# A change to a kernel

A Trainium2 kernel in raw Bass. Each change is traced through the code before it is run; then its result is given, and at the end why.

## The inputs

From the reference program:

~~~python
D_MODEL = 1024
BATCH = 1
SEQ = 512
DEPTH = 2
HEAD_DIM = 64
N_HEADS = 16
D_MIX = N_HEADS * HEAD_DIM
N_HEADS_A = 8
N_KV_A = 2
WINDOW = 128
N_HEADS_B = 4
MOBA_BLOCK = 256
MOBA_TOPK = 3
N_HEADS_C = 4
C_KV_LATENT = 128
N_IDX_HEADS = 4
IDX_DIM = 64
DSA_TOPK = 256
D_FF = 2816
N_BUCKETS = 32
MAX_DISTANCE = 128
RMS_EPS = 1e-6
Q_BLOCK = 128
A_Q = N_HEADS_A * HEAD_DIM
A_KV = N_KV_A * HEAD_DIM
B_QKV = N_HEADS_B * HEAD_DIM
C_Q = N_HEADS_C * HEAD_DIM
C_QIDX = N_IDX_HEADS * IDX_DIM
COL_SIZES = (A_Q, A_KV, A_KV, B_QKV, B_QKV, B_QKV, C_Q, C_KV_LATENT, C_QIDX, IDX_DIM, N_IDX_HEADS)
D_IN = A_Q + 2 * A_KV + 3 * B_QKV + C_Q + C_KV_LATENT + C_QIDX + IDX_DIM + N_IDX_HEADS
GRID_W = 64
CTX_LEN = 256
A_HEADS = 8
A_KV_HEADS = 2
A_WINDOW = 128
A_BLOCK = 128
B_HEADS = 8
NA_ROWS = 8
NA_COLS = 16
QA_W = A_HEADS * HEAD_DIM
KVA_W = A_KV_HEADS * HEAD_DIM
QKVB_W = B_HEADS * HEAD_DIM
EVEN_IN = QA_W + 2 * KVA_W + 3 * QKVB_W
EVEN_OUT = (A_HEADS + B_HEADS) * HEAD_DIM
def setup_inputs(seed=0):
    out = dict(first_inputs(seed))
    for name, value in second_inputs(seed + 1).items():
        if name != "x":
            out[name + "_2"] = value
    return out
def setup_inputs(seed=0):
    import zlib
    import numpy as np
    out = dict(_drawn_inputs(seed))
    spreads = {}
    factors = {'attn_sinks': 8.0,
     'kv_norm_c': 4.72,
     'norm_mix_2': 6.447,
     'a_q_norm_2': 8.0,
     'a_k_norm_2': 8.0,
     'a_sink_2': 8.0,
     'b_q_norm_2': 8.0,
     'b_k_norm_2': 8.0,
     'b_rpb_2': 8.0,
     'o_qa_norm_2': 8.0,
     'o_kva_norm_2': 6.425,
     'o_qn_nope_2': 8.0,
     'o_qn_rope_2': 8.0,
     'o_kn_nope_2': 8.0,
     'o_kn_rope_2': 8.0}
    for name, (base, spread) in spreads.items():
        noise = np.random.default_rng([zlib.crc32(name.encode()), seed]).standard_normal(out[name].shape)
        drawn = base * np.exp(spread * noise) if base else spread * noise
        out[name] = jnp.asarray(drawn.astype(out[name].dtype))
    for name, factor in factors.items():
        out[name] = (out[name] * factor).astype(out[name].dtype)
    return out
~~~

## The kernel

This version passes the check below. Parts that the changes do not touch are left out, as marked.

~~~python
from contextlib import ExitStack
import numpy as np
import concourse.bass as bass
from concourse import mybir
F32 = mybir.dt.float32
F32R = mybir.dt.float32r
ACT = mybir.ActivationFunctionType
ALU = mybir.AluOpType
AX = mybir.AxisListType.X
D = 1024
KC = D // 128
T = 512
CT = 256
NQ = T // 128
# ... lines 15 to 33 left out
def program(nc, io):
    top = ExitStack()
    uid = [0]
    def name(base):
        uid[0] += 1
        return f"{base}_{uid[0]}"
    def sb(ctx, base, shape, dt=F32):
        return ctx.enter_context(nc.sbuf_tensor(name(base), shape, dt))
    with top:
        ps = top.enter_context(nc.psum_tensor("ps", [128, 8, 512], F32))
        X = sb(top, "x", [128, KC, T])
        ident = sb(top, "ident", [128, 128])
        ones = sb(top, "ones", [128, 128])
        head_ones = sb(top, "head_ones", [128, 128])
        eps = sb(top, "eps", [128, 1])
# ... lines 49 to 58 stand in the diff
        near_bias = nc.dram_tensor("near_bias", [8, 128, 896], F32, kind="Internal").ap()
        class Sems:
            def __init__(self):
                self.ctx = ExitStack()
                self.all = []
            def __call__(self, base):
                s = self.ctx.enter_context(nc.semaphore(name(base)))
# ... lines 66 to 80 left out
        def vec(key, n=KC, at=0):
            a = io["vec_at"][key] + at
            return vecs[:, a:a + n]
        class Stream:
            def __init__(self, ctx, S, tiles, n_raw, n_hl, total=None):
                self.tiles, self.n_raw, self.n_hl = tiles, n_raw, n_hl
                self.total = total or tiles.shape[0]
                self.raw = sb(ctx, "w_raw", [128, n_raw, 1024])
                self.hi = sb(ctx, "w_hi", [128, n_hl, 1024], F32R)
                self.lo = sb(ctx, "w_lo", [128, n_hl, 1024], F32R)
                self.landed = [S("w_landed") for _ in range(n_raw)]
                self.hi_done, self.lo_done, self.used = S("w_hi_done"), S("w_lo_done"), S("w_used")
            def load(self, sp, base=0):
                R = self.n_raw
                rounds, rest = divmod(self.total, R)
                def fetch(r, n):
                    at = base + n
                    src = self.tiles[at] if isinstance(at, int) else \
                        self.tiles[bass.ds(at, 1)].rearrange("a p n -> (a p) n")
                    sp.dma_start(self.raw[:, r, :], src).then_inc(self.landed[r], 16)
# ... lines 101 to 110 left out
            def split_hi(self, act, n, i=0, step=0):
# ... lines 112 to 114 left out
                act.wait_ge(self.landed[n % R], 16 * (n // R + 1) + i * (16 * step // R))
                if n >= H:
                    act.wait_ge(self.used, n - H + 1 + i * step)
                act.activation(self.hi[:, n % H, :], self.raw[:, n % R, :], ACT.Copy).then_inc(self.hi_done, 1)
            def split_lo(self, dve, n, i=0, step=0):
                if n >= self.total:
                    return
                dve.wait_ge(self.hi_done, n + 1 + i * step)
# ... lines 123 to 128 left out
            def ready(self, pe, n, i=0, step=0):
                pe.wait_ge(self.lo_done, n + 1 + i * step)
# ... lines 131 to 140 left out
        class Norm:
            def __init__(self, S, tmp, src, n, gain, shift, out, bank=7, nk=KC):
                self.src, self.n, self.gain, self.shift, self.out, self.bank = src, n, gain, shift, out, bank
                self.nk, self.tmp = nk, tmp
                self.sq_done, self.sum_done, self.root_done, self.inv_done = S("sq"), S("sum"), S("root"), S("inv")
                self.scaled, self.hi_done, self.lo_done = S("scaled"), S("norm_hi"), S("norm_lo")
# ... lines 147 to 175 left out
            def vector(self, dve):
                inv, h = self.tmp["inv"], self.tmp["h"]
                def scale(c):
                    dve.scalar_tensor_tensor(out=h[:, c % 3, 0:self.n], in0=self.src(c), scalar=self.gain(c),
                                             in1=inv[:, 0:self.n], op0=ALU.mult, op1=ALU.mult
                                             ).then_inc(self.scaled, 1)
                def rest(c):
# ... lines 183 to 186 left out
                    else:
                        m = dve.scalar_tensor_tensor(out=self.out(1, c), in0=h[:, c % 3, 0:self.n],
                                                     scalar=self.shift(c), in1=hi, op0=ALU.add, op1=ALU.subtract)
# ... lines 190 to 194 left out
                        dve.wait_ge(self.lo_done, c - 2)
                    scale(c)
                    rest(c - 1)
# ... lines 198 to 205 stand in the diff
                if buffers:
                    self.mid, self.val, self.hi, self.lo = buffers.mid, buffers.val, buffers.hi, buffers.lo
                else:
                    self.mid = [sb(ctx, "mid", [128, 2, s["n"]]) for s in streams]
                    self.val = [sb(ctx, "val", [128, 2, s["n"]]) for s in streams]
                    self.hi = [sb(ctx, "a_hi", [128, 4, s["n"]], F32R) for s in streams]
                    self.lo = [sb(ctx, "a_lo", [128, 4, s["n"]], F32R) for s in streams]
                self.mid_done, self.val_done = S("mid"), S("val")
                self.hi_done, self.lo_done = S("a_hi"), S("a_lo")
                self.down_done, self.x_done = S("down"), S("x_done")
# ... lines 216 to 223 left out
            def run(self, eng, up, down):
# ... lines 225 to 231 left out
                with eng.Fori(1, 1 + left) as i:
# ... lines 233 to 239 left out
            def tensor(self, pe, h_ready):
                st = self.st
                def up(c, i, u):
                    step = u * self.per
                    for k in range(self.up):
                        n = self.up_tile(c, k)
                        j = k // 2 if self.swiglu else k
# ... lines 247 to 258 left out
                def down(c, i, u):
                    step = u * self.per
# ... lines 261 to 279 left out
            def down_bank(self, o, s):
                return 4 + o % 4 if len(self.streams) == 1 else 4 + 2 * (o % 2) + s
            def scalar(self, act):
                st = self.st
                def up(c, i, u):
                    step = u * self.per
                    for k in range(self.up):
                        n = self.up_tile(c, k)
                        st.split_hi(act, n + st.n_hl, i, step)
                        if self.swiglu and k % 2 == 0:
                            continue
                        j = k // 2 if self.swiglu else k
                        act.wait_ge(st.used, n + 1 + i * step)
                        if c >= 1:
                            act.wait_ge(self.val_done, self.vals(c - 1, j) + i * (2 * u))
                        for s, stream in enumerate(self.streams):
                            bank = self.up_bank(j, 0 if self.swiglu else s)
                            m = act.activation(self.mid[s][:, j, :], ps[:, bank, 0:stream["n"]],
                                               ACT.Silu if self.swiglu else ACT.Relu)
                        m.then_inc(self.mid_done, 1)
                        act.wait_ge(self.val_done, self.vals(c, j) + i * (2 * u))
                        for s, stream in enumerate(self.streams):
# ... lines 302 to 307 left out
            def vector(self, dve):
                st = self.st
                def rest(c, j, i, u):
                    dve.wait_ge(self.hi_done, self.vals(c, j) + i * (2 * u))
                    for s, stream in enumerate(self.streams):
# ... lines 313 to 315 left out
                    m.then_inc(self.lo_done, 1)
                def up(c, i, u):
                    step = u * self.per
# ... lines 319 to 324 stand in the diff
                        dve.wait_ge(self.mid_done, self.vals(c, j) + i * (2 * u))
                        if c >= 1:
                            dve.wait_ge(self.lo_done, self.vals(c - 1, j) + i * (2 * u))
                        for s, stream in enumerate(self.streams):
                            other = ps[:, self.up_bank(j, 1), 0:stream["n"]] if self.swiglu else self.mid[s][:, j, :]
                            m = dve.tensor_tensor(self.val[s][:, j, :], self.mid[s][:, j, :], other, ALU.mult)
# ... lines 331 to 333 left out
                def down(c, i, u):
                    step = u * self.per
                    for g in range(2):
                        n = self.down_tile(c, g)
                        for q in range(4):
                            if q < 3:
                                dve.wait_ge(self.down_done, 3 * (2 * c + g) + q + 1 + i * (6 * u))
                            else:
                                dve.wait_ge(st.used, n + 1 + i * step)
                            o = 4 * g + q
                            for s, stream in enumerate(self.streams):
                                m = dve.scalar_tensor_tensor(
                                    out=stream["x"][:, o, :], in0=ps[:, self.down_bank(8 * c + o, s), 0:stream["n"]],
                                    scalar=self.gains(s, o), in1=stream["x"][:, o, :], op0=ALU.mult, op1=ALU.add)
# ... lines 348 to 350 left out
                        st.split_lo(dve, n + st.n_hl, i, step)
# ... lines 352 to 354 left out
        class Project:
            def __init__(self, S, st, first, streams, gains):
                self.st, self.n0, self.streams, self.gains = st, first, streams, gains
                self.x_done = S("proj_x")
            def tensor(self, pe, o_ready):
                o_ready(pe)
                for g in range(2):
                    for p in range(4):
                        n = self.n0 + 4 * g + p
                        self.st.ready(pe, n)
                        if g == 1 and p == 0 and len(self.streams) > 1:
# ... lines 366 to 398 left out
        class Attention:
            def __init__(self, S, tmp, units, groups, turns, q_wide=None):
                self.units, self.groups, self.turns, self.tmp, self.q_wide = units, groups, turns, tmp, q_wide
                self.q_zero, self.q_ready = S("q_zero"), S("q_ready")
                self.scored, self.biased, self.piece_done, self.exped = S("scored"), S("biased"), S("piece"), S("exped")
                self.turned, self.by_act, self.by_dve, self.pv_done = S("turned"), S("pt_act"), S("pt_dve"), S("pv")
                self.arg_done, self.sink_done, self.den_done, self.inv_done = S("arg"), S("sink"), S("den"), S("inv")
                self.out_done = S("o_norm")
                self.chunk_turned, self.chunk_hi, self.chunk_lo = S("ot"), S("ot_hi"), S("ot_lo")
                self.tgroups = []
                self.t_end = []
                self.act_n, self.dve_n = [0], [0]
                for u, unit in enumerate(units):
                    nb = len(unit["v"])
                    for b in range(0, nb, 4):
                        self.tgroups.append((u, b, min(4, nb - b)))
                    self.t_end.append(len(self.tgroups))
                self.pieces = []
                n = 0
                for unit in units:
                    self.pieces.append(n)
                    n += len(unit["keys"]) - 1
                self.sinks_before = [sum(g["minus_sinks"] is not None for g in groups[:k]) for k in range(len(groups) + 1)]
                self.turn_at, self.turn_n = {}, {}
                n = 0
                for g in sorted(turns):
                    self.turn_at[min(8 * g + 8, len(units) - 1)] = g
                    self.turn_n[g] = n
                    n += len(turns[g]) // 4
                self.turn_total = n
# ... lines 429 to 435 left out
            def tensor(self, pe, ready):
# ... lines 437 to 461 left out
                def turn_probabilities(u):
                    pe.wait_ge(self.exped, u + 1)
                    for t in self.range_of(u):
                        _, b, nb = self.tgroups[t]
# ... lines 466 to 504 left out
            def scalar(self, act, ready=None):
                tmp, units = self.tmp, self.units
                def exp(u):
# ... lines 508 to 513 left out
                    act.activation(tmp["s"][:, u % 2, 0:n], tmp["s"][:, u % 2, 0:n], ACT.Exp,
                                   bias=tmp["nm"][:, u % 16:u % 16 + 1], scale=-1.0,
                                   accum_out=tmp["sums"][:, u % 16:u % 16 + 1]).then_inc(self.exped, 1)
# ... lines 517 to 549 left out
            def vector(self, dve, before_unit=None, ready=None):
# ... lines 551 to 580 left out
                def normalise(g):
                    r = 8 * (g % 2)
                    sums, inv = tmp["sums"][:, r:r + 8], tmp["inv"][:, r:r + 8]
                    dve.wait_ge(self.exped, 8 * g + 8)
                    if self.groups[g]["minus_sinks"] is not None:
                        dve.wait_ge(self.sink_done, self.sinks_before[g] + 1)
                        dve.tensor_tensor(tmp["den"][:, :], sums, tmp["es"][:, :], ALU.add).then_inc(self.den_done, 1)
                        dve.wait_ge(self.den_done, self.sinks_before[g] + 1)
                        sums = tmp["den"][:, :]
                    dve.reciprocal(inv, sums).then_inc(self.inv_done, 1)
# ... lines 591 to 629 left out
        class HeadTiles:
            def __init__(self, S, work, st, items, rot=None, cos=None, sin=None):
                self.items, self.st, self.w, self.rot, self.cos, self.sin = items, st, work, rot, cos, sin
                self.projected, self.sq_done, self.raw_done, self.sum_done = S("proj"), S("hsq"), S("raw"), S("hsum")
                self.root_done, self.inv_done, self.t_done = S("hroot"), S("hinv"), S("ht")
                self.rotated, self.cos_done, self.sin_done, self.out_done = S("rot"), S("cos"), S("sin"), S("hout")
                self.norms = [sum(not x["plain"] for x in items[:k]) for k in range(len(items) + 1)]
                self.parts = [sum(not x["tiles"] for x in items[:k]) for k in range(len(items) + 1)]
                self.ropes = [sum(x["rope"] for x in items[:k]) for k in range(len(items) + 1)]
# ... lines 639 to 702 left out
            def vector(self, dve):
                items, w = self.items, self.w
                for i in range(len(items) + 2):
# ... lines 706 to 708 left out
                    if 1 <= i <= len(items) and not items[i - 1]["plain"]:
# ... lines 710 to 713 left out
                        if it["rope"]:
                            if k >= 1 and self.ropes[k - 1]:
                                dve.wait_ge(self.out_done, self.ropes[k - 1])
                            dve.scalar_tensor_tensor(out=w["t"][:, self.norms[k] % 2, 0:n], in0=w["raw"][:, self.norms[k] % 2, 0:n],
                                                     scalar=it["gain"], in1=w["inv"][:, 0:n], op0=ALU.mult,
                                                     op1=ALU.mult).then_inc(self.t_done, 1)
# ... lines 720 to 725 left out
                    if 2 <= i and items[i - 2]["rope"]:
# ... lines 727 to 731 left out
                        dve.tensor_tensor(w["cos"][:, :], t[:, 0:512], self.cos, ALU.mult).then_inc(self.cos_done, 1)
# ... lines 733 to 748 left out
        def setup():
            S = Sems()
            with ExitStack() as ctx:
# ... lines 752 to 754 left out
                cond = sb(ctx, "cond", [2, D])
# ... lines 756 to 758 left out
                with nc.Block(no_gpsimd_drain=True) as block:
                    @block.sync
                    def _(sp):
                        for dst, src in ((ident, "ident"), (ones, "ones"), (head_ones, "head_ones"), (vecs, "vecs"),
                                         (tab, "bias_table"), (hot, "bucket_lines"), (cond, "cond")):
                            sp.dma_start(dst[:], io[src]).then_inc(small, 16)
                        sp.dma_start(X[:], io["x"]).then_inc(loaded, 16)
# ... lines 766 to 771 left out
                        sp.dma_start(silu_cond, cond[:]).then_inc(line_out, 16)
# ... lines 773 to 775 left out
                    def _(act):
                        act.wait_ge(small, 112)
                        act.activation(cond[:], cond[:], ACT.Silu).then_inc(cond_done, 1)
                    @block.tensor
                    def _(pe):
# ... lines 781 to 787 left out
                    def _(dve):
# ... lines 789 to 795 left out
        def conditioning(CX):
            S = Sems()
            with ExitStack() as ctx:
# ... lines 799 to 801 left out
                with nc.Block(no_gpsimd_drain=True) as block:
                    @block.sync
                    def _(sp):
                        sp.dma_start(CX[:], io["ctx"]).then_inc(ctx_in, 16)
                        sp.wait_ge(ctx_in, 16)
                    @block.scalar
                    def _(act):
# ... lines 809 to 818 left out
                    def _(pe):
# ... lines 820 to 824 left out
                    def _(dve):
                        for layer in range(DEPTH):
                            b = vec(f"ada_b{layer}", 48).rearrange("p (k s) -> p k s", s=1).broadcast_to([128, 48, 2])
                            dve.tensor_tensor(mod[:, layer], mod[:, layer], b, ALU.add).then_inc(summed, 1)
                        dve.wait_ge(summed, DEPTH)
                        for layer in range(DEPTH):
                            for half, key, at in ((0, "norm_mix", 8), (1, "norm_mlp", 32)):
                                gain = vec(f"{key}{layer}").rearrange("p (k s) -> p k s", s=1).broadcast_to([128, KC, 2])
                                dve.scalar_tensor_tensor(out=mod_x[:, layer, half], in0=mod[:, layer, at:at + 8, :],
                                                         scalar=1.0, in1=gain, op0=ALU.add, op1=ALU.mult
                                                         ).then_inc(summed, 1)
                        dve.wait_ge(inv_done, 1)
                        for c in range(KC):
                            dve.scalar_tensor_tensor(out=X[:, c, :], in0=X[:, c, :], scalar=vec("final_norm", 1, c),
                                                     in1=inv[:, :], op0=ALU.mult, op1=ALU.mult)
                S.close()
        def first_block():
            with ExitStack() as ctx:
# ... lines 843 to 855 left out
                VC, QI, KI = sb(ctx, "vc", [128, NQ, 64]), sb(ctx, "q_idx", [128, 2, T]), sb(ctx, "k_idx", [128, T])
                WI = sb(ctx, "w_idx", [128, NQ, 4])
                work = sb(ctx, "topk", [128, 1152])
                best = sb(ctx, "best8", [128, 8])
                scratch = sb(ctx, "scratch", [128, 8, 512])
                first_layers(ctx, shared, Hh, Hl, near, far, lv, upc, nsink, tri, QA, KD, VA, QB, KB, VB, QC, CKV, KCc, VC,
                             QI, KI, WI, work, best, scratch)
        def first_layers(ctx, shared, Hh, Hl, near, far, lv, upc, nsink, tri, QA, KD, VA, QB, KB, VB, QC, CKV, KCc, VC,
                         QI, KI, WI, work, best, scratch):
# ... lines 865 to 875 stand in the diff
            at = attention_temps(ctx, scratch[:, 0:2, :], scratch[:, 2:4, :])
            stream = {"n": T, "h": (Hh, Hl), "x": X}
            small, vecs_in = S("small"), S("vecs_in")
# ... lines 879 to 883 left out
            mlp_a = Mlp(ctx, S, st, 0, [stream], True, lambda s, o: 0.5)
            mlp_b = Mlp(ctx, S, st, n_f2, [stream], True, lambda s, o: 0.5, mlp_a)
            proj = Project(S, st, n_out, [stream], lambda s, o: None)
            order = [("T", [(QI[:, 0, :], 0, 128, 1.0)]), ("T", [(QI[:, 1, :], 0, 128, 1.0)]),
# ... lines 888 to 934 left out
            def topk_rounds():
                state = {"n": 0, "sem": 3}
                def one(dve):
# ... lines 938 to 943 left out
                    dve.max(best[:, :], work[:, a:e]).then_inc(topk, 1)
                    dve.wait_ge(topk, state["sem"] + 1)
                    dve.match_replace(work[:, a:e], best[:, :], work[:, a:e], -3e38).then_inc(topk, 1)
                    state["sem"] += 2
                    if r == TOPK_ROUNDS - 1:
                        dve.wait_ge(topk, state["sem"])
                        dve.tensor_scalar(work[:, a:e], work[:, a:e], -2e38, BIG, ALU.is_gt, ALU.mult
                                          ).then_inc(sel_done, 1)
# ... lines 952 to 958 stand in the diff
                        sp.dma_start(lv[:], io["layer_vecs"][bass.ds(layer, 1)].rearrange("a p n -> (a p) n")
                                     ).then_inc(vecs_in, 16)
# ... lines 961 to 1000 stand in the diff
                            def fetch(j):
                                pool.dma_start(raw[:, j % 2, :], io["near"][bass.ds(layer * 4 + j, 1)]
                                               .rearrange("a p n -> (a p) n")).then_inc(near_read[j % 2], 16)
# ... lines 1004 to 1014 stand in the diff
                                                   ).then_inc(near_step, 1)
                                pool.wait_ge(near_step, j + 1)
                                pool.dma_start(near_bias[bass.ds(layer * 4 + j, 1)].rearrange("a p n -> (a p) n"),
# ... lines 1018 to 1026 stand in the diff
                                last = [v for v, kk in comb_of.items() if kk == k - 2][0]
                                pool.wait_ge(att.biased, last + 1)
                            if k == 0:
                                pool.wait_ge(small, 64)
                            pool.wait_ge(sel_done, qb)
                            a, e = spans[qb]
# ... lines 1033 to 1039 stand in the diff
                        mlp_a.tensor(pe, lambda eng, s, c: eng.wait_ge(norms[0].lo_done, c + 1))
                        norms[1].tensor(pe)
                        def index_scores():
                            pe.wait_ge(evac, 3)
                            for n, (qb, i) in enumerate((q, i) for q in range(1, NQ) for i in range(4)):
# ... lines 1045 to 1048 left out
                                pe.matmul(ps[:, 4 + n % 2, 0:nk], QI[r, i // 2, 128 * qb:128 * qb + 128], KI[r, 0:nk],
# ... lines 1050 to 1060 left out
                        for j, (kind, dst) in enumerate(order):
# ... lines 1062 to 1100 left out
                        mlp_b.tensor(pe, lambda eng, s, c: eng.wait_ge(norms[2].lo_done, c + 1))
                    @block.scalar
                    def _(act):
                        st.start(st.split_hi, act)
                        norms[0].scalar(act)
                        act.dma_start(upc[:], io["w_kv_up"][bass.ds(layer, 1)].rearrange("a p n -> (a p) n")
                                      ).then_inc(small, 16)
                        head = 128 * 640
                        act.dma_start(near[:], bass.AP(bias_rows.tensor, 383, [[639, 128], [head, 8], [1, 256]])
                                      ).then_inc(small, 16)
                        act.dma_start(far[:], bass.AP(bias_rows.tensor, 8 * head + 127, [[639, 128], [head, 8], [1, 512]])
                                      ).then_inc(small, 16)
# ... lines 1113 to 1119 stand in the diff
                            act.wait_ge(st.used, n + 1)
                            if kind == "V":
                                m = act.activation(dst, ps[:, j % 4, :].rearrange("p (q n) -> p q n", n=128), ACT.Copy)
# ... lines 1123 to 1128 left out
                            if j == IDX_AFTER:
                                for i, (qb, _) in enumerate((q, i) for q in range(1, NQ) for i in range(4)):
# ... lines 1131 to 1151 left out
                        att.scalar(act, lambda eng: eng.wait_ge(evac, N_IN1))
                        proj.scalar(act)
                        norms[2].scalar(act, proj.x_ready)
# ... lines 1155 to 1171 stand in the diff
                        for j in range(N_IN1):
                            st.split_lo(dve, n_mix + j + st.n_hl)
                            if j == IDX_AFTER:
                                n = 0
                                for qb in range(1, NQ):
                                    a, e = spans[qb]
                                    for i in range(4):
                                        dve.wait_ge(relu_done, n + 1)
                                        w = WI[:, qb, i:i + 1]
                                        if i == 0:
                                            m = dve.tensor_scalar(work[:, a:e], relu[:, n % 2, 0:e - a], w, None, ALU.mult)
                                        else:
                                            dve.wait_ge(acc_done, n)
                                            m = dve.scalar_tensor_tensor(out=work[:, a:e], in0=relu[:, n % 2, 0:e - a],
                                                                         scalar=w, in1=work[:, a:e], op0=ALU.mult,
                                                                         op1=ALU.add)
# ... lines 1188 to 1190 left out
                                    dve.tensor_tensor(work[:, e - 128:e], work[:, e - 128:e], tri[:, :], ALU.add
                                                      ).then_inc(topk, 1)
                            if j > IDX_AFTER:
                                for _ in range(4):
                                    rounds(dve)
                            if j == CKV_AFTER + 1:
                                dve.wait_ge(ckv_inv, 1)
                                dve.scalar_tensor_tensor(out=CKV[:, :], in0=CKV[:, :], scalar=lv[:, 24:25], in1=relu[:, 0, :],
                                                         op0=ALU.mult, op1=ALU.mult).then_inc(ckv_n, 1)
# ... lines 1200 to 1204 left out
                            if u in comb_of:
                                eng.wait_ge(comb_done, comb_of[u] + 1)
                        att.vector(dve, combined)
# ... lines 1208 to 1214 stand in the diff
            return (lambda c: mod_x[:, layer, half, c, s:s + 1]), (lambda c: mod[:, layer, 24 * half + c, s:s + 1])
        def gate(layer, half):
            return lambda s, o: mod[:, layer, 24 * half + 16 + o, s:s + 1]
        def even_layer(CX):
            S = Sems()
            N2 = T + CT
            with ExitStack() as ctx:
# ... lines 1222 to 1231 left out
                nsink, gains = sb(ctx, "minus_sinks", [128, 8]), sb(ctx, "gains", [128, 4])
                st = Stream(ctx, S, io["w_even"], 3, 2)
# ... lines 1234 to 1248 left out
                for s, stream in enumerate(xs):
# ... lines 1250 to 1358 left out
                with nc.Block() as block:
                    @block.sync
                    def _(sp):
                        for dst, src in ((window, "window"), (cos, "cos"), (sin, "sin"), (rot, "rotation")):
                            sp.dma_start(dst[:], io[src]).then_inc(small, 16)
                        st.load(sp)
                    @block.gpsimd
                    def _(pool):
# ... lines 1367 to 1374 left out
                    def _(pe):
# ... lines 1376 to 1383 left out
                    def _(act):
# ... lines 1385 to 1391 left out
                    def _(dve):
                        st.start(st.split_lo, dve)
                        dve.memset(zeros[:, :], 0.0).then_inc(prepared, 1)
                        dve.tensor_scalar(nsink[:, :], vec("a_sink", 8), -1.0, None, ALU.mult).then_inc(prepared, 1)
                        for j, (key, scale) in enumerate((("a_q_norm", -0.125), ("a_k_norm", 1.0),
                                                          ("b_q_norm", -0.125), ("b_k_norm", 1.0))):
                            dve.tensor_scalar(gains[:, j:j + 1], vec(key, 1), scale, None, ALU.mult).then_inc(prepared, 1)
# ... lines 1399 to 1410 left out
        def mlp_layer(layer, CX):
            S = Sems()
            with ExitStack() as ctx:
# ... lines 1414 to 1427 left out
                with nc.Block(no_gpsimd_drain=True) as block:
                    @block.sync
                    def _(sp):
                        st.load(sp, layer * MLP_TILES)
                    @block.tensor
                    def _(pe):
# ... lines 1434 to 1439 left out
                    def _(act):
# ... lines 1441 to 1445 left out
                    def _(dve):
# ... lines 1447 to 1451 left out
        def odd_layer(CX):
            S = Sems()
            N2 = T + CT
            with ExitStack() as ctx:
# ... lines 1456 to 1569 left out
                with nc.Block(no_gpsimd_drain=True) as block:
                    @block.sync
                    def _(sp):
                        for dst, src in ((cos, "mla_cos"), (sin, "mla_sin"), (rot, "mla_rotation"),
                                         (mla_ones, "mla_ones")):
                            sp.dma_start(dst[:], io[src]).then_inc(small, 16)
                        st.load(sp)
                    @block.tensor
                    def _(pe):
# ... lines 1579 to 1600 left out
                    def _(act):
# ... lines 1602 to 1616 left out
                    def _(dve):
# ... lines 1618 to 1636 left out
        def store():
            S = Sems()
            with nc.Block(no_gpsimd_drain=True) as block:
                stored = S("stored")
                @block.sync
                def _(sp):
                    sp.dma_start(io["out"], X[:]).then_inc(stored, 16)
                    sp.wait_ge(stored, 16)
# ... lines 1645 to 1660 left out
def _rope(width, rows_of_heads, first):
    half = width // 4
# ... lines 1663 to 1666 left out
    for base in rows_of_heads:
# ... lines 1668 to 1726 left out
def _lay_out(i):
# ... lines 1728 to 1731 left out
    first = []
# ... lines 1733 to 1779 left out
    at, where = 0, {}
# ... lines 1781 to 1786 left out
def kernel(**inputs):
# ... lines 1788 to 1791 left out
    io, arrays = {"vec_at": where}, {}
    for k, v in tensors.items():
        arrays[f"in_{k}"] = np.ascontiguousarray(v)
        io[k] = nc.dram_tensor(f"in_{k}", v.shape, F32, kind="ExternalInput").ap()
    io["out"] = nc.dram_tensor("out", (128, KC, T), F32, kind="ExternalOutput").ap()
# ... lines 1797 to 1800 left out
~~~

## The check

Each version is built for the chip and then run in the instruction-level simulator with its race detector on. The run must end, and the outputs must be finite and agree with the reference within bounds. A version can fail by a data race, a semaphore race, a deadlock, NaN or inf, wrong values, a read of memory that it has not written, or a refusal by the build. The simulator fills memory that was never written with NaN and refuses most reads of bytes that still belong to an earlier tile.

## Change 1, to the kernel above

~~~diff
--- before.py
+++ after.py
@@ -49,10 +49,7 @@
         vecs = sb(top, "vecs", [128, io["vecs"].shape[1]])
         mod = sb(top, "mod", [128, DEPTH, 48, 2])
         mod_x = sb(top, "mod_x", [128, DEPTH, 2, KC, 2])
-        near_read, near_stored, near_staged = ([top.enter_context(nc.semaphore(name(base))) for _ in range(2)]
-                                               for base in ("near_read", "near_stored", "near_staged"))
-        ada_landed = [top.enter_context(nc.semaphore(name("ada_landed"))) for _ in range(2)]
-        cond_in, mask_in = (top.enter_context(nc.semaphore(name(base))) for base in ("cond_in", "mask_in"))
+        near_staged = [top.enter_context(nc.semaphore(name("near_staged"))) for _ in range(2)]
         silu_cond = nc.dram_tensor("silu_cond", [2, D], F32, kind="Internal").ap()
         bias_line = nc.dram_tensor("bias_line", [16, 640], F32, kind="Internal").ap()
         bias_rows = nc.dram_tensor("bias_rows", [16, 128, 640], F32, kind="Internal").ap()
@@ -198,8 +195,9 @@
                 rest(self.nk - 1)
                 dve.wait_ge(self.lo_done, self.nk)
         class Mlp:
-            def __init__(self, ctx, S, st, first, streams, swiglu, gains, buffers=None):
+            def __init__(self, ctx, S, st, first, streams, swiglu, gains, buffers=None, beside=None):
                 self.st, self.n0, self.streams, self.swiglu, self.gains = st, first, streams, swiglu, gains
+                self.beside = beside
                 self.up = 4 if swiglu else 2
                 self.per = self.up + 2
                 self.chunks = CH1 if swiglu else CH2
@@ -319,6 +317,8 @@
                     for k in range(self.up):
                         n = self.up_tile(c, k)
                         st.split_lo(dve, n + st.n_hl, i, step)
+                        if self.beside and c:
+                            self.beside(dve, c, k, i)
                         if self.swiglu and k % 2 == 0:
                             continue
                         j = k // 2 if self.swiglu else k
@@ -865,11 +865,16 @@
             S = Sems()
             q_wide = sb(ctx, "q_wide", [128, 4, 128])
             flat = shared[:, :, :].rearrange("p a n -> p (a n)")
-            ada_w, ada_prod, cond = (flat[:, a:a + 2048].rearrange("p (s n) -> p s n", s=2) for a in (0, 2048, 4096))
-            ada_part = flat[:, 6144:7680]
+            ADA_SLOTS = 5
+            ada_w = flat[:, 0:5120].rearrange("p (s n) -> p s n", s=ADA_SLOTS)
+            cond = flat[:, 5120:7168].rearrange("p (s n) -> p s n", s=2)
+            ada_sums = flat[:, 7168:7168 + 2 * ADA_SLOTS]
+            ada_products = (QI[:, :, :].rearrange("p a n -> p (a n)"), work[:, 0:1024])
             mod_flat = mod[:, :, :, :].rearrange("p l k s -> p (l k s)")
-            near_step = S("near_step")
-            ada_step, ada_done = S("ada_step"), S("ada_done")
+            near_step, mask_in = S("near_step"), S("mask_in")
+            near_read, near_stored = ([S(base) for _ in range(2)] for base in ("near_read", "near_stored"))
+            ada_landed = [S("ada_landed") for _ in range(ADA_SLOTS)]
+            cond_in, ada_summed, ada_kept = S("cond_in"), S("ada_summed"), S("ada_kept")
             relu, comb, O = scratch[:, 0:2, :], scratch[:, 6:8, :], scratch[:, 4:6, :]
             st = Stream(ctx, S, io["w_first"], 3, 3, LAYER1_TILES)
             nt = {"sq": scratch[:, 0:2, :], "root": scratch[:, 2, :], "inv": scratch[:, 3, :], "h": scratch[:, 4:7, :]}
@@ -952,7 +957,35 @@
                     state["n"] += 1
                     return True
                 return one
+            def conditioning_beside(half, layer):
+                def sums(dve, c, k, i):
+                    pair = (c - 1) // 2
+                    slots = range(min(3, 24 - 5 * pair)) if c % 2 else range(3, min(5, 24 - 5 * pair))
+                    made = 48 * half + 10 * pair
+                    products = [(r, a) for r in slots for a in range(2)]
+                    share = -(-len(products) // 4)
+                    for r, a in products[share * k:share * k + share]:
+                        if r == 0 and a == 0:
+                            if c == 1 and isinstance(i, int):
+                                dve.wait_ge(cond_in, 16 * (half + 1))
+                            if half or c > 1 or not isinstance(i, int):
+                                dve.wait_ge(ada_kept, 5 * half + pair + i)
+                        if a == 0:
+                            before = 0 if half == 0 else (5 if r < 4 else 4)
+                            dve.wait_ge(ada_landed[r], 16 * (before + pair + 1) + i * 16)
+                        n = made + 2 * r + a
+                        if n >= 2 or not isinstance(i, int):
+                            dve.wait_ge(ada_summed, n - 1 + i * 10)
+                        dve.tensor_tensor_reduce(ada_products[a], ada_w[:, r, :], cond[:, a, :], 1.0, 0.0, ALU.mult,
+                                                 ALU.add, ada_sums[:, 2 * r + a:2 * r + a + 1]).then_inc(ada_summed, 1)
+                    if c % 2 == 0 and k == 3:
+                        n = min(10, 48 - 10 * pair)
+                        dve.wait_ge(ada_summed, made + n + i * 10)
+                        dve.tensor_copy(mod_flat[:, bass.ds(layer * 96 + 48 * half + 10 * pair + i * 10, n)],
+                                        ada_sums[:, 0:n]).then_inc(ada_kept, 1)
+                return sums
             with nc.Fori(0, DEPTH) as layer:
+                mlp_a.beside, mlp_b.beside = conditioning_beside(0, layer), conditioning_beside(1, layer)
                 with nc.Block() as block:
                     @block.sync
                     def _(sp):
@@ -961,40 +994,18 @@
                         st.load(sp, layer * LAYER1_TILES)
                     @block.gpsimd
                     def _(pool):
-                        def conditioning_half(half):
-                            first = 24 * half
-                            def fetch(n, i=0):
-                                pool.dma_start(ada_w[:, n % 2, :],
-                                               io["w_ada"][bass.ds(layer * 48 + first + n + i * 4, 1)]
-                                               .rearrange("a p n -> (a p) n")).then_inc(ada_landed[n % 2], 16)
-                            def step(i, k, more=True):
-                                n = first + k
-                                before = 1 + 6 * n + i * 24
-                                if k == 0:
-                                    for stored in near_stored:
-                                        pool.wait_ge(stored, layer * 32 + 32)
-                                    pool.wait_ge(cond_in, layer * 32 + 16 * (half + 1))
-                                pool.wait_ge(ada_landed[k % 2], layer * 384 + 16 * (n // 2 + 1) + i * 32)
-                                pool.wait_ge(ada_step, before)
-                                w = ada_w[:, k % 2:k % 2 + 1, :].broadcast_to([128, 2, 1024])
-                                pool.tensor_tensor(ada_prod, w, cond, ALU.mult).then_inc(ada_step, 1)
-                                for level, m in enumerate((512, 256, 128, 64, 32)):
-                                    pool.wait_ge(ada_step, before + 1 + level)
-                                    if level == 0 and more:
-                                        fetch(k + 2, i)
-                                    out = ada_prod[:, :, 0:m] if m > 32 else \
-                                        ada_part[:, bass.ds(64 * k + i * 256, 64)].rearrange("p (s n) -> p s n", s=2)
-                                    pool.tensor_tensor(out, ada_prod[:, :, 0:m], ada_prod[:, :, m:2 * m], ALU.add
-                                                       ).then_inc(ada_step, 1)
-                            pool.dma_start(flat[:, 4096:6144], bass.AP(silu_cond.tensor, 0, [[0, 128], [1, 2048]])
+                        def fetch_conditioning(half):
+                            if half == 0:
+                                for stored in near_stored:
+                                    pool.wait_ge(stored, 32)
+                            pool.dma_start(flat[:, 5120:7168], bass.AP(silu_cond.tensor, 0, [[0, 128], [1, 2048]])
                                            ).then_inc(cond_in, 16)
-                            fetch(0)
-                            fetch(1)
-                            with pool.Fori(0, 5) as i:
-                                for k in range(4):
-                                    step(i, k)
-                            for k in range(20, 24):
-                                step(0, k, k + 2 < 24)
+                            for n in range(24):
+                                if n >= ADA_SLOTS:
+                                    pool.wait_ge(ada_summed, 48 * half + 2 * (n - ADA_SLOTS + 1))
+                                pool.dma_start(ada_w[:, n % ADA_SLOTS, :],
+                                               io["w_ada"][bass.ds(layer * 48 + 24 * half + n, 1)]
+                                               .rearrange("a p n -> (a p) n")).then_inc(ada_landed[n % ADA_SLOTS], 16)
                         def neighbourhood_biases():
                             raw, out = (flat[:, a:a + 1792].rearrange("p (b n) -> p b n", b=2) for a in (0, 2048))
                             mask = flat[:, 4096:4160]
@@ -1004,11 +1015,11 @@
                             pool.dma_start(mask, io["column_mask"]).then_inc(mask_in, 16)
                             fetch(0)
                             fetch(1)
-                            pool.wait_ge(mask_in, layer * 16 + 16)
+                            pool.wait_ge(mask_in, 16)
                             for j in range(4):
-                                pool.wait_ge(near_read[j % 2], layer * 32 + 16 * (j // 2 + 1))
+                                pool.wait_ge(near_read[j % 2], 16 * (j // 2 + 1))
                                 if j >= 2:
-                                    pool.wait_ge(near_stored[j % 2], layer * 32 + 16)
+                                    pool.wait_ge(near_stored[j % 2], 16)
                                 pool.tensor_tensor(out[:, j % 2, :].rearrange("p (v n) -> p v n", n=64),
                                                    mask.rearrange("p (v n) -> p v n", v=1).broadcast_to([128, 14, 64]),
                                                    raw[:, j % 2, :].rearrange("p (v n) -> p v n", n=64), ALU.subtract
@@ -1018,9 +1029,8 @@
                                                out[:, j % 2, :]).then_inc(near_stored[j % 2], 16)
                                 if j < 2:
                                     fetch(j + 2)
-                        pool.memset(ada_part[:, 0:1], 0.0).then_inc(ada_step, 1)
                         neighbourhood_biases()
-                        conditioning_half(0)
+                        fetch_conditioning(0)
                         for u, k in comb_of.items():
                             qb, h = u // 16, u % 16
                             if k >= 2:
@@ -1033,7 +1043,7 @@
                             pool.tensor_tensor(comb[:, k % 2, 0:e - a], far[:, h - 8, 512 - (e - a):512], work[:, a:e],
                                                ALU.add).then_inc(comb_done, 1)
                         pool.wait_ge(att.out_done, 2 * NQ)
-                        conditioning_half(1)
+                        fetch_conditioning(1)
                     @block.tensor
                     def _(pe):
                         norms[0].tensor(pe)
@@ -1113,7 +1123,7 @@
                         act.dma_start(tri[:], io["causal"]).then_inc(small, 16)
                         mlp_a.scalar(act)
                         norms[1].scalar(act, mlp_a.x_ready)
-                        act.wait_ge(ada_done, 1)
+                        act.wait_ge(ada_kept, 5)
                         for j, (kind, dst) in enumerate(order):
                             n = n_mix + j
                             st.split_hi(act, n + st.n_hl)
@@ -1155,17 +1165,11 @@
                         mlp_b.scalar(act)
                     @block.vector
                     def _(dve):
-                        def conditioning_sum(half):
-                            dve.wait_ge(ada_step, 1 + 6 * 24 * (half + 1))
-                            dve.tensor_reduce(mod_flat[:, bass.ds(layer * 96 + 48 * half, 48)],
-                                              ada_part.rearrange("p (k n) -> p k n", n=32), AX, ALU.add
-                                              ).then_inc(ada_done, 1)
                         st.start(st.split_lo, dve)
                         dve.wait_ge(vecs_in, 16)
                         dve.tensor_scalar(nsink[:, :], lv[:, 25:33], -1.0, None, ALU.mult).then_inc(nsink_done, 1)
                         norms[0].vector(dve)
                         mlp_a.vector(dve)
-                        conditioning_sum(0)
                         dve.wait_ge(small, 64)
                         norms[1].vector(dve)
                         rounds = topk_rounds()
@@ -1208,7 +1212,6 @@
                         proj.vector(dve)
                         norms[2].vector(dve)
                         mlp_b.vector(dve)
-                        conditioning_sum(1)
                 S.clear()
             S.ctx.close()
         def modulation(layer, half, s):
~~~

### Trace

1. The diff, in order.
- Top semaphores: `near_read`, `near_stored`, `ada_landed`, `cond_in` and `mask_in` leave the top context. Only `near_staged` (2) stays there.
- `Mlp`: new `beside`, called in the vector `up` for every `k` when `c` is nonzero.
- `first_layers`: `ada_w` is flat 0:5120 (5 slots of 1024), `cond` 5120:7168, `ada_sums` 7168:7178. `ada_products` are `QI` and `work[:, 0:1024]`. Semaphores now come from `S`.
- `conditioning_beside`: DVE products, sums and a copy into `mod_flat`.
- Pool: `fetch_conditioning` replaces the Pool arithmetic; the memset goes; near waits lose their `layer` terms.
- ACT waits `ada_kept` 5 in place of `ada_done` 1. DVE loses both `conditioning_sum` calls.

2. Semaphore lifetime. The moved semaphores come from `S`, and `S.clear()` follows each block inside the layer loop, as for `small` and `vecs_in`. Each trip counts from 0, so `near_read` 16, 32, `near_stored` 16, 32 and `mask_in` 16 are right without `layer`. Four stores give two per semaphore, 32 each, and `fetch_conditioning(0)` waits for both. No printed line uses the moved ones with an old count.

3. Pool neighbours. raw is 0:1792, out 2048:3840, mask 4096:4160. Could `ada_w` DMAs overwrite them while live? They follow `near_stored` 32 on both semaphores, which follows each subtract through `near_step`, so the inputs are read and the outputs stored. The removed memset only seeded `ada_step` with 1, and no consumer of that is left.

4. Fetch order. Tile n goes to slot n % 5. For n = 5 Pool waits `ada_summed` >= 48*half + 2, the two products of tile 0. For n = 12 it is 16, tile 7 complete. For n = 23 it is 38, tile 18 complete. Slots 0..3 get 5 tiles per half and slot 4 gets 4 (4, 9, 14, 19), which matches `before = 5 if r < 4 else 4`. Only one fetch per slot is in flight, since the next needs products that waited for the last. The Trainium skill on DMA warns against two DMAs in flight on one semaphore; the slot semaphores meet that.

5. DVE schedule. With `CH1` = 2816/256 = 11 chunks, c = 1..10 form five pairs. c = 1: slots 0..2, six products, share 2, so k = 0, 1, 2 carry two each. c = 2: slots 3 and 4, four products, one per k. Pair 4: c = 9 takes slots 0..2, c = 10 takes slot 3, two products at k = 0 and 1. The sum is 4*5 + 4 = 24 tiles, 48 products per half.

6. The rolled loop. The lines of `run` that fix `u` and the tail are left out. `with eng.Fori(1, 1 + left)` starts at 1 and `if c >= 1` guards needed waits, so the body's c starts at 1 after a static prologue. Could the loop swallow the last pair, where slot 4 has no tile? `split_lo` drops tiles past the end by `if n >= self.total: return` on a static n, so the last chunk of `mlp_b` must be static or it would wait for absent tiles already. The `i * 10` and `i * 16` terms require two chunks per trip: prologue 0..2, trips i = 1..3 for 3..8, tail 9 and 10 is the split that fits. No printed line contradicts it; the factor itself stays unseen.

7. Values by hand under that split. Half 0, i = 2, c = 1 (pair 2): `ada_kept` >= 2, `ada_landed[0]` >= 16 + 32 = 48, the third fetch, tile 10. n = 0 there, so the sum wait is -1 + 20 = 19, and 20 are done. Tail c = 9: kept 4, landed[0] 80. Half 1, c = 1: `cond_in` 32, kept 5, landed[0] 96, sum wait 47. Half 1, c = 2, slot 4: 16*(4 + 1) = 80, the fifth fetch of slot 4. All match.

8. Same-engine hazards on DVE. The Trainium skill on VectorE says program order does not make a read-after-write safe. Product n waits for n - 1 increments, so product n - 2, the last writer of the same `ada_products[a]`, is complete. The copy waits made + n: 10 after pair 0, 48 after pair 4, 96 at the end of half 1. The next pair rewrites `ada_sums` only after `ada_kept` counts that copy. `cond` needs one wait per half, which stands at the first product.

9. `QI` and `work` as product outputs. In `mlp_a` nothing else holds them. ACT fills `QI` in the projections only after `ada_kept` 5, and the fifth copy waited for all 48 products. `work` is next written by DVE after `relu_done`, with the products already waited for by the copy. In `mlp_b` the PE reads of `QI` ended before `relu_done`, met by DVE; the Pool reads of `work` ended with `comb_done`, met in `combined` for each unit in `comb_of`. Index scores rewrite `work` from `i == 0`, so nothing scribbled survives.

10. The shared buffer in half 1. Does a DMA to 0:7168 meet late attention readers? Pool waits `att.out_done` 8 first. The removed code wrote flat 0 up to 7680 after the same wait, with no wait on projection, so the footprint is no larger and the order no weaker. `ada_sums` lies inside the old `ada_part`; DVE writes it after landed data from that same Pool chain.

11. Deadlock. DVE in `mlp_a` needs Pool fetches; Pool there needs near DMAs and `ada_summed`, both obtainable. The comb phase needs later DVE work, reached once 48 sums are made; all 24 fetches need only 38. In half 1 Pool needs `out_done`, produced before `mlp_b`. No cycle appears.

12. Numbers and legality. Each sum is the dot product over 1024 for (tile n, side a), placed at 2n + a, which is `mod_flat`'s `(l k s)` order; offset layer*96 + 48*half + 10*pair + 10*i is right. Operands are fp32 SBUF on all partitions starting at partition 0, so no quadrant mismatch. `ada_sums` columns are written before the copy of 10 or 8. SBUF does not grow; semaphores in `first_layers` rise by few while the top loses eight. The argument order of `tensor_tensor_reduce` cannot be confirmed from a printed line, but reads consistently.

13. Weighing. The riskiest new access is the reuse of `ada_w` slots and of `QI` beside ACT's later writes; `pool.wait_ge(ada_summed, ...)` and `act.wait_ge(ada_kept, 5)` close them. What remains is the unseen unroll factor and tail, plus the new instruction. The forecast is a pass.

Verdict before the run: it passes the check (chance of passing: 80 in 100).

### Result

The version failed with a semaphore race.

~~~text
SemaphoreRace: Pool (I-7913) drains, which waits for semaphore $110 mask_in_42 to reach 32, the software DGE's count for the DMAs it queued on it, but the semaphore is at 16 after being decremented or cleared without a dma_reset: on hardware Pool is still waiting (dma_reset the semaphore before clearing it).
~~~

## Trying a fix

The message says that Pool's drain expects `mask_in` at 32, the software DGE's running count, while the semaphore holds 16. Pool queues one `mask_in` DMA of 16 per layer. The change made `mask_in` a semaphore of `S`, so `S.clear()` zeroes it after layer 0 without a `dma_reset`; layer 1 adds 16, while the DGE's count goes to 32. `near_read`, `near_stored`, `ada_landed` and `cond_in` take Pool DMAs too and have the same slip. The repair chosen here leaves all five uncleared and lets every wait count past layers: 16 for the mask, 32 for near and cond semaphores, 160 for slots 0 to 3, 128 for slot 4. The top context already served this way; the context of `first_layers` would free nonzero semaphores for later phases.

~~~diff
--- before.py
+++ after.py
@@ -50,5 +50,8 @@
         mod = sb(top, "mod", [128, DEPTH, 48, 2])
         mod_x = sb(top, "mod_x", [128, DEPTH, 2, KC, 2])
-        near_staged = [top.enter_context(nc.semaphore(name("near_staged"))) for _ in range(2)]
+        near_read, near_stored, near_staged = ([top.enter_context(nc.semaphore(name(base))) for _ in range(2)]
+                                               for base in ("near_read", "near_stored", "near_staged"))
+        ada_landed = [top.enter_context(nc.semaphore(name("ada_landed"))) for _ in range(5)]
+        cond_in, mask_in = (top.enter_context(nc.semaphore(name(base))) for base in ("cond_in", "mask_in"))
         silu_cond = nc.dram_tensor("silu_cond", [2, D], F32, kind="Internal").ap()
         bias_line = nc.dram_tensor("bias_line", [16, 640], F32, kind="Internal").ap()
@@ -872,8 +875,6 @@
             ada_products = (QI[:, :, :].rearrange("p a n -> p (a n)"), work[:, 0:1024])
             mod_flat = mod[:, :, :, :].rearrange("p l k s -> p (l k s)")
-            near_step, mask_in = S("near_step"), S("mask_in")
-            near_read, near_stored = ([S(base) for _ in range(2)] for base in ("near_read", "near_stored"))
-            ada_landed = [S("ada_landed") for _ in range(ADA_SLOTS)]
-            cond_in, ada_summed, ada_kept = S("cond_in"), S("ada_summed"), S("ada_kept")
+            near_step = S("near_step")
+            ada_summed, ada_kept = S("ada_summed"), S("ada_kept")
             relu, comb, O = scratch[:, 0:2, :], scratch[:, 6:8, :], scratch[:, 4:6, :]
             st = Stream(ctx, S, io["w_first"], 3, 3, LAYER1_TILES)
@@ -968,10 +969,10 @@
                         if r == 0 and a == 0:
                             if c == 1 and isinstance(i, int):
-                                dve.wait_ge(cond_in, 16 * (half + 1))
+                                dve.wait_ge(cond_in, layer * 32 + 16 * (half + 1))
                             if half or c > 1 or not isinstance(i, int):
                                 dve.wait_ge(ada_kept, 5 * half + pair + i)
                         if a == 0:
                             before = 0 if half == 0 else (5 if r < 4 else 4)
-                            dve.wait_ge(ada_landed[r], 16 * (before + pair + 1) + i * 16)
+                            dve.wait_ge(ada_landed[r], layer * (160 if r < 4 else 128) + 16 * (before + pair + 1) + i * 16)
                         n = made + 2 * r + a
                         if n >= 2 or not isinstance(i, int):
@@ -998,5 +999,5 @@
                             if half == 0:
                                 for stored in near_stored:
-                                    pool.wait_ge(stored, 32)
+                                    pool.wait_ge(stored, layer * 32 + 32)
                             pool.dma_start(flat[:, 5120:7168], bass.AP(silu_cond.tensor, 0, [[0, 128], [1, 2048]])
                                            ).then_inc(cond_in, 16)
@@ -1016,9 +1017,9 @@
                             fetch(0)
                             fetch(1)
-                            pool.wait_ge(mask_in, 16)
+                            pool.wait_ge(mask_in, layer * 16 + 16)
                             for j in range(4):
-                                pool.wait_ge(near_read[j % 2], 16 * (j // 2 + 1))
+                                pool.wait_ge(near_read[j % 2], layer * 32 + 16 * (j // 2 + 1))
                                 if j >= 2:
-                                    pool.wait_ge(near_stored[j % 2], 16)
+                                    pool.wait_ge(near_stored[j % 2], layer * 32 + 16)
                                 pool.tensor_tensor(out[:, j % 2, :].rearrange("p (v n) -> p v n", n=64),
                                                    mask.rearrange("p (v n) -> p v n", v=1).broadcast_to([128, 14, 64]),
~~~

No semaphore that Pool's DMAs raise is cleared now, so each drain finds the DGE's count. Per layer, slots 0 to 3 get ten fetches and slot 4 gets eight, which gives the 160 and 128. The new risks are DVE waits that combine `layer` and `i`, three more semaphores held through later phases than in the original, and wrong values behind the first fault. The old run reached layer 1's drain, which favours a pass. Chance of passing: 87 in 100.

The patched version passed the check.

The run confirms the cause for `mask_in`, the semaphore that the message names; the other four names, moved back in the same patch, were not tested alone, and no chip run of the patched version is shown. The patch cures the fault. It gives up only the move of these semaphores into `S`, and keeps the five slots, the DVE products and the `beside` calls.

## Why change 1 failed

The rule comes from the message: a semaphore counted by the software DGE needs a `dma_reset` before it is cleared, when a Pool drain afterwards waits for the DGE's count on it. Before the change these semaphores lay outside `S` and were never cleared in the loop, and the `layer *` terms let the waits rise with the DGE's count. By the message a chip is harmed too: "on hardware Pool is still waiting". No chip run is shown.

The trace in hindsight. Step 2 went wrong: "Each trip counts from 0, so `near_read` 16, 32 ... are right without `layer`." It tested only the kernel's own waits, and took `small` and `vecs_in` as models. Their printed DMAs are issued by `sp` and `act`; the moved ones are issued by `pool`. That a clear also resets the DGE's count was assumed.

The old code gave the hint. The printed semaphores with `layer *` counts on Pool DMAs all lived at the top, while those of the SP and ACT DMAs came from `S`. The plain `nc.Block()` also differs from the `no_gpsimd_drain=True` blocks.

Step 11, "No cycle appears", never visited Pool's drain at the block's end. Step 13 then named as what remains only "the unseen unroll factor and tail, plus the new instruction", which leaves out the clearing of the moved semaphores.

Step 12 says semaphores in `first_layers` "rise by few". The printed lines add 13 and remove `ada_step` and `ada_done`, 11 more; with eight gone from the top the net is 3. The patched version puts 11 back at the top, so these three extra semaphores are held through the later phases as well.

To carry over. When a semaphore that a Pool-issued DMA increments comes to be cleared, here by moving into a set cleared on each loop trip, check for a `dma_reset` before the clear and for a Pool drain afterwards. Matching the kernel's explicit waits to the cleared value is not enough.
